# RMS-norm statistics for the two post-mixer norms: wide row sums through a float32r ones matmul, scratch reuse, and PE warm-up counts

A Trainium2 kernel in Tile, reviewed for correctness before it was run.

## The reference

~~~python
import math
import jax, jax.numpy as jnp
from jax import lax
import numpy as np
D_MODEL = 2048
BATCH = 1
SEQ = 256
DEPTH = 2
N_A_LAYERS = DEPTH // 2
N_B_LAYERS = DEPTH - N_A_LAYERS
GLA_HEADS = 4
GLA_KEY_DIM = D_MODEL // 2
GLA_VAL_DIM = D_MODEL
GLA_DK = GLA_KEY_DIM // GLA_HEADS
GLA_DV = GLA_VAL_DIM // GLA_HEADS
GATE_RANK = 16
GATE_NORMALIZER = 16.0
GLA_CHUNK = 64
GLA_IN_DIM = 2 * GLA_KEY_DIM + 2 * GLA_VAL_DIM + GATE_RANK
ATT_HEADS = 16
HEAD_DIM = D_MODEL // ATT_HEADS
WINDOWS = (128, 512, 2048)
DILATIONS = (1, 4, 16)
N_BRANCH = 3
ATT_BLOCK = 128
D_FF = 5632
CONV_WIDTH = 3
EPS = 1e-6
kernel_name = "yoco_gla_dilated_swa_convglu"
def rmsnorm(x, g):
    x32 = x.astype(jnp.float32)
    y = x32 * lax.rsqrt(jnp.mean(x32 * x32, axis=-1, keepdims=True) + EPS)
    return (y * g.astype(jnp.float32)).astype(x.dtype)
def alibi_slopes(n):
    def pow2_slopes(m):
        start = 2.0 ** (-8.0 / m)
        return [start ** (i + 1) for i in range(m)]
    if math.log2(n).is_integer():
        s = pow2_slopes(n)
    else:
        c = 2 ** math.floor(math.log2(n))
        s = pow2_slopes(c) + pow2_slopes(2 * c)[0::2][: n - c]
    return jnp.asarray(np.array(s, dtype=np.float32))
def gla_mixer(h, w_in, w_a2, b_a2, head_norm, w_out):
    bsz, s_len, _ = h.shape
    n_chunks = s_len // GLA_CHUNK
    f32 = jnp.float32
    proj = h @ w_in
    q, k, v, r, a = jnp.split(
        proj, [GLA_KEY_DIM, 2 * GLA_KEY_DIM, 2 * GLA_KEY_DIM + GLA_VAL_DIM,
               2 * GLA_KEY_DIM + 2 * GLA_VAL_DIM], axis=-1)
    log_alpha = jax.nn.log_sigmoid((a @ w_a2 + b_a2).astype(f32)) / GATE_NORMALIZER
    def chunks(t, hd):
        return t.astype(f32).reshape(bsz, n_chunks, GLA_CHUNK, GLA_HEADS, hd).transpose(1, 0, 3, 2, 4)
    qc = chunks(q, GLA_DK) * (GLA_DK ** -0.5)
    kc = chunks(k, GLA_DK)
    vc = chunks(v, GLA_DV)
    cum = jnp.cumsum(chunks(log_alpha, GLA_DK), axis=3)
    last = cum[:, :, :, -1:, :]
    q_dec = qc * jnp.exp(cum)
    k_inv = kc * jnp.exp(-cum)
    k_to_end = kc * jnp.exp(last - cum)
    causal = jnp.tril(jnp.ones((GLA_CHUNK, GLA_CHUNK), dtype=bool))
    scores = jnp.where(causal, jnp.einsum('nbhtk,nbhsk->nbhts', q_dec, k_inv), 0.0)
    o_intra = jnp.einsum('nbhts,nbhsv->nbhtv', scores, vc)
    def step(state, xs):
        q_n, k_n, v_n, dec_n = xs
        o_n = jnp.einsum('bhtk,bhkv->bhtv', q_n, state)
        state = state * dec_n[..., None] + jnp.einsum('bhsk,bhsv->bhkv', k_n, v_n)
        return state, o_n
    state0 = jnp.zeros((bsz, GLA_HEADS, GLA_DK, GLA_DV), f32)
    _, o_inter = lax.scan(step, state0, (q_dec, k_to_end, vc, jnp.exp(last[:, :, :, 0, :])))
    o = (o_intra + o_inter).transpose(1, 0, 3, 2, 4).reshape(bsz, s_len, GLA_HEADS, GLA_DV)
    o = rmsnorm(o, head_norm)
    gate = jax.nn.silu(r.astype(f32)).reshape(bsz, s_len, GLA_HEADS, GLA_DV)
    o = (o * gate).reshape(bsz, s_len, GLA_VAL_DIM).astype(h.dtype)
    return o @ w_out
def to_dilated(t, d):
    bsz, s_len, nh, e = t.shape
    return t.reshape(bsz, s_len // d, d, nh, e).transpose(0, 2, 1, 3, 4)
def n_blocks(sub_len):
    return -(-sub_len // ATT_BLOCK)
def to_query_blocks(t, d):
    td = to_dilated(t, d)
    bsz, _, sub_len, nh, e = td.shape
    nb = n_blocks(sub_len)
    td = jnp.pad(td, ((0, 0), (0, 0), (0, nb * ATT_BLOCK - sub_len), (0, 0), (0, 0)))
    return td.reshape(bsz, d, nb, ATT_BLOCK, nh, e)
def to_key_blocks(t, d):
    td = to_dilated(t, d)
    bsz, _, sub_len, nh, e = td.shape
    nb = n_blocks(sub_len)
    td = jnp.pad(td, ((0, 0), (0, 0), (ATT_BLOCK, nb * ATT_BLOCK - sub_len), (0, 0), (0, 0)))
    return td.reshape(bsz, d, nb + 1, ATT_BLOCK, nh, e)
def from_blocks(t, d, s_len):
    bsz, _, nb, _, nh, e = t.shape
    t = t.reshape(bsz, d, nb * ATT_BLOCK, nh, e)[:, :, : s_len // d]
    return t.transpose(0, 2, 1, 3, 4).reshape(bsz, s_len, nh, e)
def shared_kv(h, kv_norm, w_kv):
    bsz, s_len, _ = h.shape
    kv = rmsnorm(h, kv_norm) @ w_kv
    k, v = jnp.split(kv, 2, axis=-1)
    k = k.reshape(bsz, s_len, ATT_HEADS, HEAD_DIM)
    v = v.reshape(bsz, s_len, ATT_HEADS, HEAD_DIM)
    return [(to_key_blocks(k, d), to_key_blocks(v, d)) for d in DILATIONS]
def dilated_branch(qb, kb, vb, d, keys_back, slopes):
    nb = qb.shape[2]
    s_prev = jnp.einsum('brnqhe,brnkhe->brnhqk', qb, kb[:, :, :-1])
    s_cur = jnp.einsum('brnqhe,brnkhe->brnhqk', qb, kb[:, :, 1:])
    s = jnp.concatenate([s_prev, s_cur], axis=-1).astype(jnp.float32) * (HEAD_DIM ** -0.5)
    qa = jnp.arange(ATT_BLOCK)
    kc = jnp.arange(2 * ATT_BLOCK)
    j = qa[:, None] - kc[None, :] + ATT_BLOCK
    key_sub = jnp.arange(nb)[:, None] * ATT_BLOCK - ATT_BLOCK + kc[None, :]
    valid = ((j >= 0) & (j <= keys_back))[None] & (key_sub >= 0)[:, None, :]
    alibi = -slopes[:, None, None] * (j * d).astype(jnp.float32)[None]
    s = jnp.where(valid[None, None, :, None], s + alibi[None, None, None], -jnp.inf)
    m = jnp.max(s, axis=-1, keepdims=True)
    p = jnp.exp(s - m)
    l = jnp.sum(p, axis=-1, keepdims=True)
    o = (jnp.einsum('brnhqk,brnkhe->brnqhe', p[..., :ATT_BLOCK], vb[:, :, :-1])
         + jnp.einsum('brnhqk,brnkhe->brnqhe', p[..., ATT_BLOCK:], vb[:, :, 1:]))
    o = o / l.transpose(0, 1, 2, 4, 3, 5)
    lse = (m + jnp.log(l)).transpose(0, 1, 2, 4, 3, 5)
    return o, lse
def dilated_mixer(h, kv_blocks, w_q, w_out):
    bsz, s_len, _ = h.shape
    q = (h @ w_q).reshape(bsz, s_len, N_BRANCH, ATT_HEADS, HEAD_DIM)
    slopes = alibi_slopes(ATT_HEADS)
    outs, lses = [], []
    for g in range(N_BRANCH):
        d = DILATIONS[g]
        kb, vb = kv_blocks[g]
        o, lse = dilated_branch(to_query_blocks(q[:, :, g], d), kb, vb, d, WINDOWS[g] // d, slopes)
        outs.append(from_blocks(o, d, s_len))
        lses.append(from_blocks(lse, d, s_len))
    w = jax.nn.softmax(jnp.stack(lses, axis=0), axis=0)
    o = jnp.sum(w * jnp.stack(outs, axis=0), axis=0)
    return o.reshape(bsz, s_len, ATT_HEADS * HEAD_DIM).astype(h.dtype) @ w_out
def conv_glu(h, w_up, conv_w, conv_b, w_down):
    u, g = jnp.split(h @ w_up, 2, axis=-1)
    gp = jnp.pad(g, ((0, 0), (CONV_WIDTH - 1, 0), (0, 0)))
    g = conv_w[0] * gp[:, :-2] + conv_w[1] * gp[:, 1:-1] + conv_w[2] * gp[:, 2:] + conv_b
    return (jax.nn.gelu(g, approximate=False) * u) @ w_down
def setup_inputs(seed: int = 0) -> dict:
    key = jax.random.key(seed)
    ks = jax.random.split(key, 17)
    f32 = jnp.float32
    def nrm(k, shape, fan_in):
        return jax.random.normal(k, shape, f32) * (fan_in ** -0.5)
    def gain(k, shape):
        return 1.0 + 0.02 * jax.random.normal(k, shape, f32)
    return {
        "x": jax.random.normal(ks[0], (BATCH, SEQ, D_MODEL), f32),
        "attn_norm": gain(ks[1], (DEPTH, D_MODEL)),
        "gla_w_in": nrm(ks[2], (N_A_LAYERS, D_MODEL, GLA_IN_DIM), D_MODEL),
        "gla_w_a2": nrm(ks[3], (N_A_LAYERS, GATE_RANK, GLA_KEY_DIM), GATE_RANK),
        "gla_b_a2": 0.1 * jax.random.normal(ks[4], (N_A_LAYERS, GLA_KEY_DIM), f32),
        "gla_head_norm": gain(ks[5], (N_A_LAYERS, GLA_DV)),
        "gla_w_out": nrm(ks[6], (N_A_LAYERS, GLA_VAL_DIM, D_MODEL), GLA_VAL_DIM),
        "kv_norm": gain(ks[7], (D_MODEL,)),
        "w_kv": nrm(ks[8], (D_MODEL, 2 * ATT_HEADS * HEAD_DIM), D_MODEL),
        "dsa_w_q": nrm(ks[9], (N_B_LAYERS, D_MODEL, N_BRANCH * ATT_HEADS * HEAD_DIM), D_MODEL),
        "dsa_w_out": nrm(ks[10], (N_B_LAYERS, ATT_HEADS * HEAD_DIM, D_MODEL), ATT_HEADS * HEAD_DIM),
        "ffn_norm": gain(ks[11], (DEPTH, D_MODEL)),
        "ffn_w_up": nrm(ks[12], (DEPTH, D_MODEL, 2 * D_FF), D_MODEL),
        "ffn_conv_w": nrm(ks[13], (DEPTH, CONV_WIDTH, D_FF), CONV_WIDTH),
        "ffn_conv_b": 0.02 * jax.random.normal(ks[14], (DEPTH, D_FF), f32),
        "ffn_w_down": nrm(ks[15], (DEPTH, D_FF, D_MODEL), D_FF),
        "final_norm": gain(ks[16], (D_MODEL,)),
    }
def reference(x, attn_norm, gla_w_in, gla_w_a2, gla_b_a2, gla_head_norm, gla_w_out,
              kv_norm, w_kv, dsa_w_q, dsa_w_out, ffn_norm, ffn_w_up, ffn_conv_w,
              ffn_conv_b, ffn_w_down, final_norm):
    h = x
    kv_blocks = None
    for i in range(DEPTH):
        if i < N_A_LAYERS:
            h = h + gla_mixer(rmsnorm(h, attn_norm[i]), gla_w_in[i], gla_w_a2[i], gla_b_a2[i],
                              gla_head_norm[i], gla_w_out[i])
        else:
            if i == N_A_LAYERS:
                kv_blocks = shared_kv(h, kv_norm, w_kv)
            j = i - N_A_LAYERS
            h = h + dilated_mixer(rmsnorm(h, attn_norm[i]), kv_blocks, dsa_w_q[j], dsa_w_out[j])
        h = h + conv_glu(rmsnorm(h, ffn_norm[i]), ffn_w_up[i], ffn_conv_w[i], ffn_conv_b[i],
                         ffn_w_down[i])
    return rmsnorm(h, final_norm)
_drawn_inputs = setup_inputs
def setup_inputs(seed=0):
    import zlib
    import numpy as np
    out = dict(_drawn_inputs(seed))
    spreads = {}
    factors = {'gla_head_norm': 4.28,
     'kv_norm': 7.868,
     'ffn_norm': 2.849,
     'ffn_conv_b': 4.137,
     'final_norm': 2.907}
    for name, (base, spread) in spreads.items():
        noise = np.random.default_rng([zlib.crc32(name.encode()), seed]).standard_normal(out[name].shape)
        drawn = base * np.exp(spread * noise) if base else spread * noise
        out[name] = __import__('jax').numpy.asarray(drawn.astype(out[name].dtype))
    for name, factor in factors.items():
        out[name] = (out[name] * factor).astype(out[name].dtype)
    return out
~~~

## The kernel before

This version passed the check below.

~~~python
import itertools
from contextlib import ExitStack
import concourse.bass as bass
from concourse import mybir
from concourse.masks import make_identity
from concourse._compat import with_exitstack
F32 = mybir.dt.float32
F32R = mybir.dt.float32r
AF = mybir.ActivationFunctionType
ALU = mybir.AluOpType
AX = mybir.AxisListType
PSUM = bass.MemoryType.PSUM
P = 128
D = 2048
KT = D // P
T = 256
DEPTH = 2
GH = 4
GK = 1024
GV = 2048
DK = GK // GH
DV = GV // GH
RANK = 16
GNORM = 16.0
CH = 64
AH = 16
HD = 128
NBR = 3
DILATIONS = (1, 4, 16)
KEYS_BACK = 128
DFF = 5632
FFT = DFF // P
EPS = 1e-6
NEG = -1.0e30
C2 = 2
LOOK = 5
DOWN_GROUPS = ((0, 3), (3, 6), (6, 9), (9, 11))
G_ATT0, G_FFN0, G_KV, G_ATT1, G_FFN1, G_HN, G_CONV = 0, 16, 32, 48, 64, 80, 84
PK_COLS = G_CONV + 2 * 4 * FFT
def slopes():
    import numpy as np
    start = 2.0 ** (-8.0 / AH)
    return [float(np.float32(start ** (i + 1))) for i in range(AH)]
class Tasks:
    def __init__(self):
        self.now = 0
        self.seq = 0
        self.todo = []
    def later(self, chunks, fn):
        self.seq += 1
        self.todo.append((self.now + chunks, self.seq, fn))
    def tick(self):
        while True:
            due = sorted(t for t in self.todo if t[0] <= self.now)
            if not due:
                break
            self.todo.remove(due[0])
            due[0][2]()
        self.now += 1
class Weights:
    def __init__(self, tc, pool, order, tasks):
        self.tc = tc
        self.nc = tc.nc
        self.pool = pool
        self.order = order
        self.tasks = tasks
        self.ready = []
        self.raw = []
        self.used = 0
    def load(self):
        i = len(self.raw)
        key, src, r0, c0 = self.order[i]
        v = src[r0 : r0 + 2 * C2 * P, c0 : c0 + 512].rearrange("(k p) n -> p k n", p=P)
        if i % 2 == 0:
            self.pair = self.pool.tile([P, 2 * C2, 512], F32, tag="raw", name=f"raw{i}", bufs=3)
        t = self.pair
        if i == 0:
            for k in range(C2):
                self.nc.sync.dma_start(t[:, k, :], v[:, k, :])
        elif i < 4:
            k = C2 * (i % 2)
            v = src[r0 : r0 + C2 * P, c0 : c0 + 512].rearrange("(k p) n -> p k n", p=P)
            self.nc.sync.dma_start(t[:, k : k + C2, :], v)
        else:
            self.nc.sync.dma_start(t, v)
            self.raw.append(t[:, :C2, :])
            self.raw.append(t[:, C2:, :])
            return
        self.raw.append(t[:, C2 * (i % 2) : C2 * (i % 2) + C2, :])
    def split(self):
        i = len(self.ready)
        raw = self.raw[i]
        wh = self.pool.tile([P, C2, 512], F32R, tag="wh", name=f"wh{i}", bufs=4)
        wl = self.pool.tile([P, C2, 512], F32R, tag="wl", name=f"wl{i}", bufs=4)
        if i < KT // C2:
            keep = self.tc.keep_in_program_order
            for k in range(C2):
                for n in self.operand(C2 * i + k):
                    keep(n)
                keep(self.nc.scalar.activation(wh[:, k, :], raw[:, k, :], AF.Copy))
                keep(self.nc.vector.tensor_sub(
                    wl[:, k, :], raw[:, k, :], wh[:, k, :].bitcast(F32)
                ))
            keep(self.keep_x(C2 * i))
        else:
            a = self.nc.scalar.activation(wh, raw, AF.Copy)
            v = self.nc.vector.tensor_sub(wl, raw, wh.bitcast(F32))
            if i < KT // C2 + 4:
                self.tc.keep_in_program_order(a)
                self.tc.keep_in_program_order(v)
        self.raw[i] = None
        self.ready.append((wh, wl))
    def between(self, n):
        self.transposes(n + 1)
        if n + 1 < KT // C2:
            self.split()
    def get(self, key):
        self.tasks.tick()
        assert self.order[self.used][0] == key, (self.order[self.used][0], key)
        n = self.used
        if n == 0:
            self.transposes(0)
        while len(self.raw) < min(n + LOOK, len(self.order)):
            self.load()
        while len(self.ready) < min(n + (1 if n < KT // C2 - 1 else 3), len(self.order)):
            self.split()
        w = self.ready[n]
        self.ready[n] = None
        self.used += 1
        return w
@with_exitstack
def trunk_kernel(ctx, tc, x, pk, w_a, wa2b, w_in, w_gout, w_kv, w_q, w_aout, w_up, w_down,
                 fnorm, tri_in, dist_in, out):
    nc = tc.nc
    S = ctx.enter_context
    const = S(tc.tile_pool(name="const", bufs=1))
    small = S(tc.tile_pool(name="small", bufs=2))
    xpool = S(tc.tile_pool(name="xpool", bufs=32))
    wpool = S(tc.tile_pool(name="wpool", bufs=4))
    acc = S(tc.tile_pool(name="acc", bufs=6, space=PSUM))
    misc = S(tc.tile_pool(name="misc", bufs=2, space=PSUM))
    order = []
    def plan(key, src, r0, nkt, c0):
        for k in range(0, nkt, C2):
            order.append(((key, c0, r0 + k * P), src, r0 + k * P, c0))
    for j in range(2):
        plan("in", w_in, 0, KT, GK + 512 * j)
    for j in range(4):
        plan("in", w_in, 0, KT, 2 * GK + 512 * j)
    for j in range(2):
        plan("in", w_in, 0, KT, 512 * j)
    for j in range(4):
        plan("in", w_in, 0, KT, 2 * GK + GV + 512 * j)
    out_parts = [(j, 0, KT) for j in range(4)]
    late_parts = [(0, 0, 12), (1, 0, 12), (0, 12, KT), (1, 12, KT), (2, 0, KT), (3, 0, KT)]
    for j, k0, k1 in out_parts:
        plan("gout", w_gout, k0 * P, k1 - k0, 512 * j)
    def plan_ffn(l):
        for g0, g1 in DOWN_GROUPS:
            for i in range(g0, g1):
                plan(f"up{l}", w_up[l], 0, KT, DFF + 512 * i)
                plan(f"up{l}", w_up[l], 0, KT, 512 * i)
            for j in range(4):
                plan(f"down{l}", w_down[l], 512 * g0, 4 * (g1 - g0), 512 * j)
    plan_ffn(0)
    for j in range(8):
        plan("kv", w_kv, 0, KT, 512 * j)
    for j in range(4):
        for b in range(NBR):
            plan("q", w_q, 0, KT, D * b + 512 * j)
    for j, k0, k1 in late_parts:
        plan("aout", w_aout, k0 * P, k1 - k0, 512 * j)
    plan_ffn(1)
    tasks = Tasks()
    later = tasks.later
    W = Weights(tc, wpool, order, tasks)
    ident = const.tile([P, P], F32, name="ident")
    make_identity(nc, ident)
    pks = const.tile([P, PK_COLS], F32, name="pks")
    nc.scalar.dma_start(pks[:, :G_CONV], pk[:, :G_CONV])
    ones = const.tile([P, P], F32, name="ones")
    nc.vector.memset(ones, 1.0)
    epsc = const.tile([P, 1], F32, name="epsc")
    nc.vector.memset(epsc, EPS)
    warm = const.tile([P, 1], F32, name="warm")
    nc.scalar.activation(warm, epsc, AF.Sqrt)
    pw = misc.tile([P, 512], F32, tag="m", name="pw")
    def warm_up(n):
        for _ in range(n):
            tc.keep_in_program_order(
                nc.tensor.matmul(pw[:, :P], ones, ones, start=True, stop=True)
            )
    warm_up(5)
    hT = const.tile([P, KT, T], F32, name="hT")
    def newton_rsqrt(dst, ss, n, inv, name):
        v = small.tile([P, n], F32, tag=f"nv{n}", name=name + "v")
        s = small.tile([P, n], F32, tag=f"ns{n}", name=name + "s")
        nc.scalar.activation(s, ss, AF.Sqrt, bias=epsc, scale=inv)
        nc.vector.tensor_scalar(v, ss, inv, EPS, ALU.mult, ALU.add)
        nc.vector.reciprocal(dst, s)
        if n == 1:
            nc.vector.scalar_tensor_tensor(s, dst, v, dst, ALU.mult, ALU.mult)
        else:
            nc.vector.tensor_mul(s, dst, dst)
            nc.vector.tensor_mul(s, s, v)
        nc.vector.tensor_scalar(s, s, -0.5, 1.5, ALU.mult, ALU.add)
        nc.vector.tensor_mul(dst, dst, s)
    class Norm:
        def __init__(self, name):
            self.name = name
            self.acc = None
            self.rb = self.rt = None
        def add(self, k):
            sq = small.tile([P, 2, T], F32, tag="sq", name=f"{self.name}sq{k}", bufs=2)
            nc.scalar.activation(sq, hT[:, k : k + 2, :], AF.Square)
            if self.acc is None:
                self.acc = sq
            else:
                nc.vector.tensor_add(self.acc, self.acc, sq)
        def sums(self):
            ps = misc.tile([P, 512], F32, tag="m", name=self.name + "ps")
            for h in range(2):
                for a in range(2):
                    nc.tensor.matmul(
                        ps[:, h : h + 1], self.acc[:, a, h * P : (h + 1) * P], ones[:, 0:1],
                        start=(a == 0), stop=(a == 1),
                    )
            self.root(ps[:, :2])
        def root(self, ss):
            self.rt = small.tile([P, 2], F32, tag="rt", name=self.name + "rt")
            newton_rsqrt(self.rt, ss, 2, 1.0 / D, self.name)
            self.dg = []
            for h in range(2):
                dg = small.tile([P, P], F32, tag="dg", name=f"{self.name}dg{h}", bufs=2)
                nc.vector.tensor_scalar(dg, ident, self.rt[:, h : h + 1], None, ALU.mult)
                self.dg.append(dg)
        def spread(self):
            pb = misc.tile([P, 512], F32, tag="m", name=self.name + "pb")
            for h in range(2):
                nc.tensor.matmul(
                    pb[:, h * P : (h + 1) * P], ones, self.dg[h], start=True, stop=True
                )
            self.rb = small.tile([P, T], F32, tag="rb", name=self.name + "rb")
            nc.scalar.activation(self.rb, pb[:, :T], AF.Copy)
        def schedule(self):
            later(1, self.sums)
            later(3, self.spread)
    def split_scaled(dst, src, gain):
        a = nc.scalar.activation(dst[:, 0, :], src, AF.Copy, scale=gain)
        v = nc.vector.scalar_tensor_tensor(
            dst[:, 1, :], src, gain, dst[:, 0, :].bitcast(F32), ALU.mult, ALU.subtract
        )
        return a, v
    def make_x(k, goff, name):
        t = xpool.tile([P, 2, T], F32R, tag="x", name=f"{name}{k}")
        split_scaled(t, hT[:, k, :], pks[:, goff + k : goff + k + 1])
        return t
    def proj_t(key, xs, c0, r0, evac, first=False, k0=0, k1=None):
        k1 = len(xs) if k1 is None else k1
        ps = [acc.tile([P, 512], F32, tag="a", name=f"pt_{key}_{c0}_{r0}_{i}") for i in range(4)]
        for k in range(k0, k1, C2):
            wh, wl = W.get((key, c0, r0 + (k - k0) * P))
            pin = tc.keep_in_program_order if first else lambda n: n
            def high(i, kk):
                pin(nc.tensor.matmul(
                    ps[i], wh[:, kk, i * P : (i + 1) * P],
                    xs[k + kk].rearrange("p a t -> p (a t)"), start=k + kk == k0, stop=False,
                ))
            def low(i, kk):
                pin(nc.tensor.matmul(
                    ps[i][:, T:], wl[:, kk, i * P : (i + 1) * P], xs[k + kk][:, 0, :],
                    start=False, stop=k + kk == k1 - 1,
                ))
            if first:
                for kk in range(C2):
                    for i in range(4):
                        if (i, kk) == (0, 1):
                            W.between(k // C2)
                        high(i, kk)
                        low(i, kk)
            else:
                for i in range(4):
                    for part in (high, low):
                        for kk in range(C2):
                            part(i, kk)
        for i in range(4):
            evac(i, ps[i][:, :T], ps[i][:, T:])
    def proj_last(key, xs, c0, r0, evac):
        nkt = len(xs)
        ws = [W.get((key, c0, r0 + k * P)) for k in range(0, nkt, C2)]
        for h, n0, n1 in ((0, 0, 512), (1, 0, 256), (1, 256, 512)):
            ps = acc.tile([P, 512], F32, tag="a", name=f"pl_{key}_{c0}_{r0}_{h}_{n0}")
            pv = ps[:, : n1 - n0]
            hs = slice(h * P, (h + 1) * P)
            for k in range(nkt):
                wh, wl = ws[k // C2]
                wh, wl = wh[:, k % C2, n0:n1], wl[:, k % C2, n0:n1]
                nc.tensor.matmul(pv, xs[k][:, 0, hs], wh, start=(k == 0), stop=False)
                nc.tensor.matmul(pv, xs[k][:, 0, hs], wl, start=False, stop=False)
                nc.tensor.matmul(pv, xs[k][:, 1, hs], wh, start=False, stop=(k == nkt - 1))
            evac(h, pv, n0, n1)
    def proj_n(key, xs, c0, r0, evac):
        nkt = len(xs)
        ps = [acc.tile([P, 512], F32, tag="a", name=f"pn_{key}_{c0}_{r0}_{i}") for i in range(2)]
        for k in range(0, nkt, C2):
            wh, wl = W.get((key, c0, r0 + k * P))
            for h in range(2):
                for kk in range(C2):
                    xk = xs[k + kk]
                    st, sp = k + kk == 0, k + kk == nkt - 1
                    hs = slice(h * P, (h + 1) * P)
                    nc.tensor.matmul(ps[h], xk[:, 0, hs], wh[:, kk, :], start=st, stop=False)
                    nc.tensor.matmul(ps[h], xk[:, 0, hs], wl[:, kk, :], start=False, stop=False)
                    nc.tensor.matmul(ps[h], xk[:, 1, hs], wh[:, kk, :], start=False, stop=sp)
        for h in range(2):
            evac(h, ps[h])
    def combine(pool, hi, lo, scale, dst, name, bufs=3):
        t = pool.tile([P, T], F32, tag="cmb", name=name, bufs=bufs)
        nc.scalar.activation(t, lo, AF.Copy)
        nc.vector.tensor_add(t, t, hi)
        nc.vector.tensor_mul(dst, t, scale)
    def residual(j, i, hi, lo):
        b = 4 * j + i
        nc.vector.tensor_add(hT[:, b, :], hT[:, b, :], hi)
        nc.vector.tensor_add(hT[:, b, :], hT[:, b, :], lo)
    def gla():
        g = ExitStack()
        pool = g.enter_context(tc.tile_pool(name="gla", bufs=1))
        xtok = pool.tile([P, 2, D], F32, tag="xv", name="xtok")
        xv = x.rearrange("(h p) d -> p h d", p=P)
        ssx = pool.tile([P, 2, 4], F32, name="ssx")
        norm = Norm("n0")
        xs = [None] * KT
        def load_x(k):
            nc.sync.dma_start(xtok[:, :, k * P : (k + 2) * P], xv[:, :, k * P : (k + 2) * P])
        for n in range(4):
            load_x(2 * n)
            W.load()
        load_x(8)
        load_x(10)
        W.load()
        load_x(12)
        load_x(14)
        keep = tc.keep_in_program_order
        xps = {}
        def transpose_x(k):
            ps = (misc if k % 4 == 0 else acc).tile(
                [P, 512], F32, tag="m" if k % 4 == 0 else "a", name=f"xt{k}"
            )
            for kk in range(2):
                for h in range(2):
                    keep(nc.tensor.transpose(
                        ps[:, kk * T + h * P : kk * T + (h + 1) * P],
                        xtok[:, h, (k + kk) * P : (k + kk + 1) * P],
                        ident,
                    ))
            xps[k] = ps
        def transposes(n):
            if n == 0:
                transpose_x(0)
                warm_up(3)
            else:
                for k in (2, 4) if n == 1 else (2 * n + 2,):
                    if k < KT:
                        transpose_x(k)
        def operand(k):
            xs[k] = xpool.tile([P, 2, T], F32R, tag="x", name=f"x0_{k}")
            ps = xps[k - k % 2][:, (k % 2) * T : (k % 2 + 1) * T]
            return split_scaled(xs[k], ps, pks[:, G_ATT0 + k : G_ATT0 + k + 1])
        def keep_x(k):
            return nc.scalar.activation(
                hT[:, k : k + 2, :].rearrange("p k t -> p (k t)"), xps[k], AF.Copy
            )
        W.transposes, W.operand, W.keep_x = transposes, operand, keep_x
        def squares(k):
            for h in range(2):
                sq = small.tile([P, 512], F32, tag="sq", name=f"xsq{k}{h}", bufs=2)
                keep(nc.scalar.activation(
                    sq, xtok[:, h, k * P : (k + 4) * P], AF.Square,
                    accum_out=ssx[:, h, k // 4 : k // 4 + 1],
                ))
        wa = pool.tile([P, KT, RANK], F32, name="wa")
        wa2 = []
        tri = pool.tile([P, P], F32, name="tri")
        kT = pool.tile([P, 8, T], F32, name="kT")
        eT = pool.tile([P, 8, T], F32, name="eT")
        el = pool.tile([P, 8, 4], F32, name="el")
        a_tok = pool.tile([P, 2, RANK], F32, name="a_tok")
        aT = pool.tile([RANK + 1, T], F32, name="aT")
        st = {}
        ls = {}
        e2 = {}
        def load_consts():
            nc.gpsimd.dma_start(wa, w_a)
            for c in range(2):
                t = pool.tile([P, 512], F32, tag="t2", name=f"wa2{c}", bufs=8)
                nc.gpsimd.dma_start(t[: RANK + 1, :], wa2b[:, c * 512 : (c + 1) * 512])
                wa2.append(t)
            nc.gpsimd.dma_start(tri, tri_in)
            nc.gpsimd.dma_start(pks[:, G_CONV:], pk[:, G_CONV:])
        def gain_a():
            nc.vector.tensor_mul(
                wa, wa, pks[:, G_ATT0 : G_ATT0 + KT].unsqueeze(2).to_broadcast([P, KT, RANK])
            )
            nc.vector.memset(aT, 1.0)
        def stats():
            sst = small.tile([P, 2], F32, tag="sst", name="sst0")
            for h in range(2):
                nc.vector.reduce_sum(sst[:, h : h + 1], ssx[:, h, :], axis=AX.X)
            norm.root(sst)
        def gate_a(h, q):
            if h == 0 and q == 0:
                st["pa"] = misc.tile([P, 512], F32, tag="m", name="pa")
            for k in range(4 * q, 4 * q + 4):
                nc.tensor.matmul(
                    st["pa"][:, 64 * h : 64 * h + RANK],
                    hT[:, k, h * P : (h + 1) * P],
                    wa[:, k, :],
                    start=(k == 0),
                    stop=(k == KT - 1),
                )
            if q == 3:
                nc.vector.tensor_scalar(
                    a_tok[:, h, :], st["pa"][:, 64 * h : 64 * h + RANK], norm.rt[:, h : h + 1],
                    None, ALU.mult,
                )
        def gate_t():
            pat = misc.tile([P, 512], F32, tag="m", name="pat")
            for h in range(2):
                nc.tensor.transpose(pat[:RANK, h * P : (h + 1) * P], a_tok[:, h, :], ident)
            nc.vector.tensor_copy(aT[:RANK, :], pat[:RANK, :T])
        def gate_z(c):
            for h in range(2):
                pz = misc.tile([P, 512], F32, tag="m", name=f"pz{h}{c}")
                nc.tensor.matmul(
                    pz, aT[:, h * P : (h + 1) * P], wa2[c][: RANK + 1, :],
                    start=True, stop=True,
                )
                t = pool.tile([P, 512], F32, tag="t2", name=f"ab{h}{c}", bufs=8)
                z = pool.tile([P, 512], F32, tag="t2", name=f"ls{h}{c}", bufs=8)
                nc.scalar.activation(t, pz, AF.Abs)
                nc.vector.tensor_scalar(z, pz, 0.0, None, ALU.min)
                ls[h, c] = z, t
        def gate_exp():
            for z, t in ls.values():
                keep(nc.scalar.activation(t, t, AF.Exp, scale=-1.0))
        def gate_ln():
            for z, t in ls.values():
                keep(nc.scalar.activation(t, t, AF.Ln, bias=ones[:, 0:1]))
                nc.vector.tensor_sub(z, z, t)
        def decay(jp):
            pc = misc.tile([P, 512], F32, tag="m", name=f"cum{jp}")
            for jj in range(2):
                c, o = divmod((2 * jp + jj) * P, 512)
                for h in range(2):
                    nc.tensor.matmul(
                        pc[:, jj * T + h * P : jj * T + (h + 1) * P],
                        ls[h, c][0][:, o : o + P], tri, start=True, stop=True,
                    )
            nc.scalar.activation(
                eT[:, 2 * jp : 2 * jp + 2, :].rearrange("p j t -> p (j t)"), pc, AF.Exp
            )
            t = pool.tile([P, 512], F32, tag="t2", name=f"e2{jp}", bufs=8)
            nc.scalar.activation(t, pc, AF.Exp, scale=-1.0)
            nc.vector.tensor_copy(
                el[:, 2 * jp : 2 * jp + 2, :], eT[:, 2 * jp : 2 * jp + 2, CH - 1 :: CH]
            )
            v = kT[:, 2 * jp : 2 * jp + 2, :].rearrange("p j t -> p (j t)")
            nc.vector.tensor_mul(v, v, t)
        later(5, load_consts)
        for n in range(4):
            later(8 + n, lambda n=n: squares(4 * n))
        later(13, stats)
        later(13, gain_a)
        later(15, norm.spread)
        for n in range(8):
            later(14 + n, lambda n=n: gate_a(n // 4, n % 4))
        later(22, gate_t)
        later(24, lambda: gate_z(0))
        later(25, lambda: gate_z(1))
        later(27, gate_exp)
        later(29, gate_ln)
        for jp in range(4):
            later(32 + 2 * jp, lambda jp=jp: decay(jp))
        def k_evac(j):
            def f(i, hi, lo):
                b = 4 * j + i
                nc.scalar.activation(kT[:, b, :], lo, AF.Copy)
                nc.vector.tensor_add(kT[:, b, :], kT[:, b, :], hi)
                later(10 if j == 0 else 5, lambda: nc.vector.tensor_mul(kT[:, b, :], kT[:, b, :], norm.rb))
            return f
        proj_t("in", xs, GK, 0, k_evac(0), first=True)
        proj_t("in", xs, GK + 512, 0, k_evac(1))
        V = pool.tile([P, 2, GV], F32, tag="xv", name="V")
        for j in range(4):
            def v_evac(h, ps, j=j):
                nc.scalar.activation(
                    V[:, h, 512 * j : 512 * (j + 1)], ps, AF.Copy, scale=norm.rt[:, h : h + 1]
                )
            proj_n("in", xs, 2 * GK + 512 * j, 0, v_evac)
        def q_evac(j):
            def f(i, hi, lo):
                b = 4 * j + i
                t = pool.tile([P, T], F32, tag="cmb", name=f"qc{b}", bufs=3)
                nc.scalar.activation(t, lo, AF.Copy)
                nc.vector.tensor_add(t, t, hi)
                nc.vector.scalar_tensor_tensor(t, t, DK ** -0.5, norm.rb, ALU.mult, ALU.mult)
                nc.vector.tensor_mul(eT[:, b, :], eT[:, b, :], t)
            return f
        sT = {}
        keys = {}
        def scores(hd):
            js = slice(2 * hd, 2 * hd + 2)
            kv = kT[:, js, :]
            def elb(n, w):
                return el[:, js, n : n + 1].to_broadcast([P, 2, w])
            e0 = pool.tile([P, 2, CH], F32, tag="dk1", name=f"e0_{hd}")
            e1 = pool.tile([P, 2, P], F32, tag="dk2", name=f"e1_{hd}")
            e2_ = pool.tile([P, 2, CH], F32, tag="dk3", name=f"e2_{hd}")
            q2 = pool.tile([P, 2, P], F32, tag="dk4", name=f"q2_{hd}")
            nc.vector.tensor_mul(e0, kv[:, :, 0:CH], elb(0, CH))
            nc.vector.tensor_mul(e1[:, :, :CH], e0, elb(1, CH))
            nc.vector.tensor_mul(e1[:, :, CH:], kv[:, :, CH : 2 * CH], elb(1, CH))
            nc.vector.tensor_mul(e2_, kv[:, :, 2 * CH : 3 * CH], elb(2, CH))
            nc.vector.tensor_copy(q2[:, :, :CH], eT[:, js, 2 * CH : 3 * CH])
            nc.vector.tensor_mul(q2[:, :, CH:], eT[:, js, 3 * CH :], elb(2, CH))
            keys[hd] = e0, e1, e2_, q2
        def scores_mm(hd):
            e0, e1, e2_, q2 = keys.pop(hd)
            js = slice(2 * hd, 2 * hd + 2)
            ps = misc.tile([P, 512], F32, tag="m", name=f"sc{hd}")
            k, q = kT[:, js, :], eT[:, js, :]
            parts = [
                (P, 0, k[:, :, :P], q[:, :, :P]),
                (CH, CH, e0, q[:, :, CH : 2 * CH]),
                (P, P, e1, q2),
                (P, 2 * P, k[:, :, P:], q[:, :, P:]),
                (CH, 2 * P + CH, e2_, q[:, :, 3 * CH :]),
            ]
            for rows, off, lh, rh in parts:
                n = rh.shape[2]
                for a in range(2):
                    nc.tensor.matmul(
                        ps[:rows, off : off + n], lh[:, a, :], rh[:, a, :],
                        start=(a == 0), stop=(a == 1),
                    )
            s = kT[:, js, :].rearrange("p j t -> p (j t)")[:, :384]
            nc.scalar.activation(s, ps[:, :384], AF.Copy)
            nc.gpsimd.affine_select(
                out=s[:, :T], in_=s[:, :T], pattern=[[1, T]], compare_op=ALU.is_ge,
                fill=0.0, base=0, channel_multiplier=-1,
            )
            nc.gpsimd.affine_select(
                out=s[:, T:], in_=s[:, T:], pattern=[[1, P]], compare_op=ALU.is_ge,
                fill=0.0, base=0, channel_multiplier=-1,
            )
            sT[hd] = s
        for j in range(2):
            proj_t("in", xs, 512 * j, 0, q_evac(j))
            for n in range(2):
                later(3 + 3 * n, lambda hd=2 * j + n: scores(hd))
                later(5 + 3 * n, lambda hd=2 * j + n: scores_mm(hd))
        os_ = [None] * KT
        heads = {}
        def head_o(hd):
            vs = slice(DV * hd, DV * (hd + 1))
            s = sT[hd]
            ss = small.tile([P, 2], F32, tag="hss", name=f"hss{hd}")
            ons = []
            for h in range(2):
                po = misc.tile([P, 512], F32, tag="m", name=f"o{hd}{h}")
                if h == 0:
                    nc.tensor.matmul(po, s[:, 0:P], V[:, 0, vs], start=True, stop=True)
                else:
                    nc.tensor.matmul(po, s[:, P:T], V[:, 0, vs], start=True, stop=False)
                    nc.tensor.matmul(po, s[:, T:], V[:, 1, vs], start=False, stop=True)
                on = pool.tile([P, 512], F32, tag="t2", name=f"on{hd}{h}", bufs=8)
                sq = small.tile([P, 512], F32, tag="sq", name=f"hsq{hd}{h}", bufs=2)
                nc.scalar.activation(on, po, AF.Copy)
                nc.scalar.activation(sq, on, AF.Square, accum_out=ss[:, h : h + 1])
                ons.append(on)
            rh = small.tile([P, 2], F32, tag="hrs", name=f"hrs{hd}")
            newton_rsqrt(rh, ss, 2, 1.0 / DV, f"hn{hd}")
            heads[hd] = ons, rh
        def head_t(hd, c2):
            ons, rh = heads[hd]
            pt = misc.tile([P, 512], F32, tag="m", name=f"ot{hd}{c2}")
            for cc in range(2):
                c = 2 * c2 + cc
                for h in range(2):
                    nc.tensor.transpose(
                        pt[:, cc * T + h * P : cc * T + (h + 1) * P],
                        ons[h][:, c * P : (c + 1) * P], ident,
                    )
            for cc in range(2):
                c = 2 * c2 + cc
                t = xpool.tile([P, 2, T], F32R, tag="x", name=f"go{hd}{c}")
                split_scaled(t, pt[:, cc * T : (cc + 1) * T], pks[:, G_HN + c : G_HN + c + 1])
                os_[4 * hd + c] = t
        for hd in range(GH):
            def r_evac(h, ps, hd=hd):
                ons, rh = heads[hd]
                t = pool.tile([P, 512], F32, tag="t2", name=f"gate{hd}{h}", bufs=8)
                nc.scalar.activation(t, ps, AF.Silu, scale=norm.rt[:, h : h + 1])
                nc.vector.scalar_tensor_tensor(
                    ons[h], ons[h], rh[:, h : h + 1], t, ALU.mult, ALU.mult
                )
            later(2, lambda hd=hd: head_o(hd))
            proj_n("in", xs, 2 * GK + GV + 512 * hd, 0, r_evac)
            later(2, lambda hd=hd: head_t(hd, 0))
            later(3, lambda hd=hd: head_t(hd, 1))
        phase.append(g)
        return os_
    def out_proj(key, os_, nrm, goff, xname, parts):
        norm = Norm(nrm)
        xs = []
        for j, k0, k1 in parts:
            def f(i, hi, lo, j=j, k1=k1):
                residual(j, i, hi, lo)
                if k1 == KT:
                    xs.append(make_x(4 * j + i, goff, xname))
                    if i % 2 == 1:
                        norm.add(4 * j + i - 1)
            proj_t(key, os_, 512 * j, k0 * P, f, k0=k0, k1=k1)
        norm.schedule()
        if phase:
            phase.pop().close()
        return norm, xs
    def ffn(l, norm, xs, last):
        f = ExitStack()
        pool = f.enter_context(tc.tile_pool(name=f"ffn{l}", bufs=1))
        cw = [G_CONV + (l * 4 + n) * FFT for n in range(4)]
        if last:
            htok = pool.tile([P, 2, D], F32, name="htok")
            fn = pool.tile([P, D], F32, name="fn")
            nc.gpsimd.dma_start(fn, fnorm.partition_broadcast(P))
            def to_tok(k, h):
                pt = misc.tile([P, 512], F32, tag="m", name=f"ht{k}{h}")
                for kk in range(4):
                    nc.tensor.transpose(
                        pt[:, kk * P : (kk + 1) * P], hT[:, k + kk, h * P : (h + 1) * P], ident
                    )
                nc.scalar.activation(htok[:, h, k * P : (k + 4) * P], pt, AF.Copy)
            for n in range(8):
                later(5 + 2 * n, lambda n=n: to_tok(4 * (n // 2), n % 2))
            ssf = pool.tile([P, 2, 5], F32, name="ssf")
            ov = out.rearrange("(h p) d -> p h d", p=P)
            def finish(h, n):
                sst = pool.tile([P, 1], F32, name=f"sst{h}")
                rf = pool.tile([P, 1], F32, name=f"rf{h}")
                nc.vector.reduce_sum(sst, ssf[:, h, :n], axis=AX.X)
                newton_rsqrt(rf, sst, 1, 1.0 / D, f"fin{h}")
                for j in range(4):
                    hv = htok[:, h, 512 * j : 512 * (j + 1)]
                    if j % 2 == 0:
                        nc.vector.tensor_scalar(hv, hv, rf, None, ALU.mult)
                    else:
                        nc.scalar.activation(hv, hv, AF.Copy, scale=rf)
                    nc.sync.dma_start(ov[:, h, 512 * j : 512 * (j + 1)], hv)
            nxt = None
            nxs = None
        else:
            nxt = Norm(f"nn{l}")
            nxs = []
        for gi, (g0, g1) in enumerate(DOWN_GROUPS):
            acts = []
            for i in range(g0, g1):
                ges = []
                def g_evac(ii, hi, lo, i=i, ges=ges):
                    ff = 4 * i + ii
                    gp = pool.tile([P, T + 2], F32, tag="gp", name=f"gp{l}_{ff}", bufs=4)
                    nc.gpsimd.memset(gp[:, 0:2], 0.0)
                    combine(pool, hi, lo, norm.rb, gp[:, 2:], f"gc{l}_{ff}", bufs=4)
                    c = pool.tile([P, T], F32, tag="ge", name=f"ge{l}_{ff}", bufs=10)
                    w = [pks[:, o + ff : o + ff + 1] for o in cw]
                    def conv():
                        nc.vector.tensor_scalar(c, gp[:, 2:], w[2], w[3], ALU.mult, ALU.add)
                        nc.vector.scalar_tensor_tensor(c, gp[:, 1 : T + 1], w[1], c, ALU.mult, ALU.add)
                        nc.vector.scalar_tensor_tensor(c, gp[:, 0:T], w[0], c, ALU.mult, ALU.add)
                        nc.scalar.activation(c, c, AF.Gelu)
                        nc.vector.tensor_mul(c, c, norm.rb)
                    later(1 + ii, conv)
                    ges.append(c)
                def u_evac(ii, hi, lo, i=i, ges=ges):
                    ff = 4 * i + ii
                    t = pool.tile([P, T], F32, tag="cmb", name=f"uc{l}_{ff}", bufs=4)
                    nc.scalar.activation(t, lo, AF.Copy)
                    nc.vector.tensor_add(t, t, hi)
                    nc.vector.tensor_mul(t, t, ges[ii])
                    a = xpool.tile([P, 2, T], F32R, tag="x", name=f"act{l}_{ff}")
                    nc.scalar.activation(a[:, 0, :], t, AF.Copy)
                    nc.vector.tensor_sub(a[:, 1, :], t, a[:, 0, :].bitcast(F32))
                    acts.append(a)
                proj_t(f"up{l}", xs, DFF + 512 * i, 0, g_evac)
                proj_t(f"up{l}", xs, 512 * i, 0, u_evac)
            final = gi == len(DOWN_GROUPS) - 1
            if final and last:
                later(4, lambda: nc.scalar.activation(warm, epsc, AF.Sqrt))
            for j in range(4):
                if not last:
                    def d_evac(i, hi, lo, j=j):
                        residual(j, i, hi, lo)
                        if final:
                            b = 4 * j + i
                            nxs.append(make_x(b, G_KV, "xkv"))
                            if i % 2 == 1:
                                nxt.add(b - 1)
                    proj_t(f"down{l}", acts, 512 * j, 512 * g0, d_evac)
                else:
                    def t_evac(h, ps, n0=0, n1=512, j=j):
                        c0, c1 = 512 * j + n0, 512 * j + n1
                        hv = htok[:, h, c0:c1]
                        nc.vector.tensor_add(hv, hv, ps)
                        if final:
                            n = j + (n0 > 0)
                            junk = small.tile([P, 512], F32, tag="sq", name=f"fj{h}{n}", bufs=2)
                            nc.scalar.activation(
                                junk[:, : c1 - c0], hv, AF.Square, accum_out=ssf[:, h, n : n + 1]
                            )
                            nc.vector.tensor_mul(hv, hv, fn[:, c0:c1])
                            if c1 == D:
                                finish(h, n + 1)
                    if final and j == 3:
                        proj_last(f"down{l}", acts, 512 * j, 512 * g0, t_evac)
                    else:
                        proj_n(f"down{l}", acts, 512 * j, 512 * g0, t_evac)
        if nxt is not None:
            nxt.schedule()
        f.close()
        return nxt, nxs
    def attention(norm, xkv):
        a = ExitStack()
        pool = a.enter_context(tc.tile_pool(name="att", bufs=1))
        sl = slopes()
        dist = pool.tile([P, NBR, T], F32, name="dist")
        nc.gpsimd.dma_start(dist, dist_in)
        rbs = pool.tile([P, T], F32, name="rbs")
        later(5, lambda: nc.vector.tensor_scalar(rbs, norm.rb, HD ** -0.5, None, ALU.mult))
        KTt = pool.tile([P, AH, T], F32, name="KTt")
        V = pool.tile([P, 2, D], F32, name="Vt")
        for j in range(4):
            def k_evac(i, hi, lo, j=j):
                combine(pool, hi, lo, norm.rb, KTt[:, 4 * j + i, :], f"akc{j}{i}", bufs=2)
            proj_t("kv", xkv, 512 * j, 0, k_evac)
        for j in range(4):
            def v_evac(h, ps, j=j):
                nc.scalar.activation(
                    V[:, h, 512 * j : 512 * (j + 1)], ps, AF.Copy, scale=norm.rt[:, h : h + 1]
                )
            proj_n("kv", xkv, D + 512 * j, 0, v_evac)
        xq = [make_x(k, G_ATT1, "xq") for k in range(KT)]
        os_ = [None] * KT
        S_ = {}
        mx = {}
        Q = {}
        def score(hd, b):
            if b == 0:
                S_[hd] = [
                    pool.tile([P, NBR, P * (h + 1)], F32, tag=f"s{h}", name=f"s{hd}{h}", bufs=4)
                    for h in range(2)
                ]
                mx[hd] = small.tile([P, 2, 2], F32, tag="mx", name=f"mx{hd}", bufs=6)
            q = Q.pop((hd, b))
            ps = misc.tile([P, 512], F32, tag="m", name=f"qk{hd}{b}")
            nc.tensor.matmul(ps[:, :P], q[:, :P], KTt[:, hd, :P], start=True, stop=True)
            nc.tensor.matmul(ps[:, P : P + T], q[:, P:], KTt[:, hd, :], start=True, stop=True)
            for h, o in ((0, 0), (1, P)):
                n = P * (h + 1)
                nc.vector.scalar_tensor_tensor(
                    S_[hd][h][:, b, :], dist[:, b, T - n :], sl[hd], ps[:, o : o + n],
                    ALU.mult, ALU.add,
                )
            if b == 1:
                for h in range(2):
                    nc.vector.reduce_max(
                        mx[hd][:, h, 0:1], S_[hd][h][:, 0:2, :].rearrange("p b n -> p (b n)"), axis=AX.X
                    )
        def softmax(hd):
            m = mx.pop(hd)
            l = small.tile([P, 2], F32, tag="l1", name=f"l{hd}", bufs=6)
            for h in range(2):
                nc.vector.reduce_max(m[:, h, 1:2], S_[hd][h][:, 2, :], axis=AX.X)
            nc.vector.tensor_tensor(m[:, :, 0], m[:, :, 0], m[:, :, 1], ALU.max)
            nc.vector.tensor_scalar(m[:, :, 0], m[:, :, 0], -1.0, None, ALU.mult)
            for h in range(2):
                sf = S_[hd][h].rearrange("p b n -> p (b n)")
                nc.scalar.activation(sf, sf, AF.Exp, bias=m[:, h, 0:1], accum_out=l[:, h : h + 1])
            nc.vector.reciprocal(l, l)
            for h in range(2):
                s = S_[hd][h]
                nc.vector.tensor_add(s[:, 0, :], s[:, 0, :], s[:, 1, :])
                nc.vector.tensor_add(s[:, 0, :], s[:, 0, :], s[:, 2, :])
                nc.vector.tensor_scalar(s[:, 0, :], s[:, 0, :], l[:, h : h + 1], None, ALU.mult)
        def weigh_t(hd):
            s0, s1 = S_[hd]
            pt = misc.tile([P, 512], F32, tag="m", name=f"pT{hd}")
            nc.tensor.transpose(pt[:, 0:P], s0[:, 0, :], ident)
            nc.tensor.transpose(pt[:, P:T], s1[:, 0, 0:P], ident)
            nc.tensor.transpose(pt[:, T : T + P], s1[:, 0, P:], ident)
            pT = s1.rearrange("p b n -> p (b n)")[:, T : T + 384]
            nc.scalar.activation(pT, pt[:, :384], AF.Copy)
        def weigh(hd):
            s1 = S_.pop(hd)[1]
            pT = s1.rearrange("p b n -> p (b n)")[:, T : T + 384]
            po = misc.tile([P, 512], F32, tag="m", name=f"ao{hd}")
            vs = slice(hd * HD, (hd + 1) * HD)
            nc.tensor.matmul(po[:, :T], V[:, 0, vs], pT[:, :T], start=True, stop=False)
            nc.tensor.matmul(po[:, P:T], V[:, 1, vs], pT[:, T:], start=False, stop=True)
            t = xpool.tile([P, 2, T], F32R, tag="x", name=f"ao_x{hd}")
            nc.scalar.activation(t[:, 0, :], po[:, :T], AF.Copy)
            nc.vector.tensor_sub(t[:, 1, :], po[:, :T], t[:, 0, :].bitcast(F32))
            os_[hd] = t
        for j in range(4):
            for b in range(NBR):
                def q_evac(i, hi, lo, j=j, b=b):
                    q = pool.tile([P, T], F32, tag="q", name=f"q{j}{b}{i}", bufs=5)
                    combine(pool, hi, lo, rbs, q, f"aqc{j}{b}{i}", bufs=2)
                    Q[4 * j + i, b] = q
                proj_t("q", xq, D * b + 512 * j, 0, q_evac)
                for i in range(4):
                    hd = 4 * j + i
                    later(1 + i, lambda hd=hd, b=b: score(hd, b))
                    if b == NBR - 1:
                        later(1 + i, lambda hd=hd: softmax(hd))
                        later(4 + i, lambda hd=hd: weigh_t(hd))
                        later(5 + i, lambda hd=hd: weigh(hd))
        phase.append(a)
        return os_
    phase = []
    go = gla()
    n1, x1 = out_proj("gout", go, "n1", G_FFN0, "x1_", out_parts)
    n2, xkv = ffn(0, n1, x1, False)
    ao = attention(n2, xkv)
    n3, x3 = out_proj("aout", ao, "n3", G_FFN1, "x3_", late_parts)
    ffn(1, n3, x3, True)
def kernel(**inputs):
    import numpy as _np
    import concourse.bacc as _bacc
    import concourse.tile as _tile
    from concourse import mybir as _mybir
    from concourse.bass_utils import run_bass_kernel_spmd as _run
    a = {k: _np.asarray(v) for k, v in inputs.items()}
    def cols(v):
        return v.reshape(-1, P).T
    parts = [cols(a["attn_norm"][0]), cols(a["ffn_norm"][0]), cols(a["kv_norm"]),
             cols(a["attn_norm"][1]), cols(a["ffn_norm"][1]), cols(a["gla_head_norm"][0])]
    for l in range(DEPTH):
        for n in range(3):
            parts.append(cols(a["ffn_conv_w"][l, n]))
        parts.append(cols(a["ffn_conv_b"][l]))
    pk = _np.concatenate(parts, axis=1)
    w_in = a["gla_w_in"][0]
    w_a = w_in[:, 2 * GK + 2 * GV :].reshape(KT, P, RANK).transpose(1, 0, 2)
    wa2b = _np.concatenate([a["gla_w_a2"][0], a["gla_b_a2"]], axis=0)
    tri = _np.zeros((P, P), _np.float32)
    for s in range(P):
        for t in range(s, (s // CH + 1) * CH):
            tri[s, t] = 1.0 / GNORM
    dist = _np.full((P, NBR, T), NEG, _np.float32)
    for b, d in enumerate(DILATIONS):
        diff = (P + _np.arange(P))[:, None] - _np.arange(T)[None, :]
        ok = (diff >= 0) & (diff % d == 0) & (diff // d <= KEYS_BACK)
        dist[:, b, :][ok] = -diff[ok]
    given = [
        ("x", a["x"][0]), ("pk", pk), ("w_a", w_a), ("wa2b", wa2b), ("w_in", w_in),
        ("w_gout", a["gla_w_out"][0]), ("w_kv", a["w_kv"]), ("w_q", a["dsa_w_q"][0]),
        ("w_aout", a["dsa_w_out"][0]), ("w_up", a["ffn_w_up"]), ("w_down", a["ffn_w_down"]),
        ("fnorm", a["final_norm"]), ("tri", tri),
        ("dist", dist),
    ]
    nc = _bacc.Bacc("TRN2", target_bir_lowering=False, num_devices=1)
    arrays, args = {}, []
    for name, v in given:
        v = _np.ascontiguousarray(v)
        arrays[f"in_{name}_dram"] = v
        args.append(nc.dram_tensor(f"in_{name}_dram", v.shape, _mybir.dt.from_np(v.dtype),
                                   kind="ExternalInput").ap())
    args.append(nc.dram_tensor("out_0_dram", (T, D), F32, kind="ExternalOutput").ap())
    with _tile.TileContext(nc) as tc:
        trunk_kernel(tc, *args)
    r = _run(nc, [arrays], core_ids=[0])
    return r.results[0]["out_0_dram"].reshape(1, T, D)
~~~

## The change

The norms that feed the two FFN blocks only need the reciprocal RMS broadcast over partitions. The change therefore gets the broadcast sum of squares from one float32r matmul with an all-ones matrix, after a high/low split that keeps fp32-level accuracy. The Newton rsqrt then runs directly on the `[P, T]` result, which removes the diagonal build and the second matmul. Its scratch comes from the existing `sq` slots so SBUF use does not grow, and the PE warm-up runs are lengthened.

~~~diff
--- before.py
+++ after.py
@@ -177,9 +177,10 @@
     ident = const.tile([P, P], F32, name="ident")
     make_identity(nc, ident)
     pks = const.tile([P, PK_COLS], F32, name="pks")
     nc.scalar.dma_start(pks[:, :G_CONV], pk[:, :G_CONV])
-    ones = const.tile([P, P], F32, name="ones")
+    ones_r = const.tile([P, P], F32R, name="ones")
+    ones = ones_r.bitcast(F32)
     nc.vector.memset(ones, 1.0)
     epsc = const.tile([P, 1], F32, name="epsc")
     nc.vector.memset(epsc, EPS)
     warm = const.tile([P, 1], F32, name="warm")
@@ -189,13 +190,17 @@
         for _ in range(n):
             tc.keep_in_program_order(
                 nc.tensor.matmul(pw[:, :P], ones, ones, start=True, stop=True)
             )
-    warm_up(5)
+    warm_up(7)
     hT = const.tile([P, KT, T], F32, name="hT")
     def newton_rsqrt(dst, ss, n, inv, name):
-        v = small.tile([P, n], F32, tag=f"nv{n}", name=name + "v")
-        s = small.tile([P, n], F32, tag=f"ns{n}", name=name + "s")
+        if n == T:
+            vs = small.tile([P, 2, T], F32, tag="sq", name=name + "vs", bufs=2)
+            v, s = vs[:, 0, :], vs[:, 1, :]
+        else:
+            v = small.tile([P, n], F32, tag=f"nv{n}", name=name + "v")
+            s = small.tile([P, n], F32, tag=f"ns{n}", name=name + "s")
         nc.scalar.activation(s, ss, AF.Sqrt, bias=epsc, scale=inv)
         nc.vector.tensor_scalar(v, ss, inv, EPS, ALU.mult, ALU.add)
         nc.vector.reciprocal(dst, s)
         if n == 1:
@@ -241,11 +246,31 @@
                     pb[:, h * P : (h + 1) * P], ones, self.dg[h], start=True, stop=True
                 )
             self.rb = small.tile([P, T], F32, tag="rb", name=self.name + "rb")
             nc.scalar.activation(self.rb, pb[:, :T], AF.Copy)
-        def schedule(self):
-            later(1, self.sums)
-            later(3, self.spread)
+        def sums_wide(self):
+            nc.vector.tensor_add(self.acc[:, 0, :], self.acc[:, 0, :], self.acc[:, 1, :])
+            t = small.tile([P, 2, T], F32R, tag="sq", name=self.name + "sp", bufs=2)
+            nc.scalar.activation(t[:, 0, :], self.acc[:, 0, :], AF.Copy)
+            nc.vector.tensor_sub(t[:, 1, :], self.acc[:, 0, :], t[:, 0, :].bitcast(F32))
+            self.parts = t
+        def roots_wide(self):
+            ps = misc.tile([P, 512], F32, tag="m", name=self.name + "pw")
+            nc.tensor.matmul(
+                ps, ones_r, self.parts.rearrange("p a t -> p (a t)"), start=True, stop=True
+            )
+            ss = self.acc[:, 0, :]
+            self.rb = small.tile([P, T], F32, tag="rb", name=self.name + "rb")
+            nc.scalar.activation(ss, ps[:, T:], AF.Copy)
+            nc.vector.tensor_add(ss, ss, ps[:, :T])
+            newton_rsqrt(self.rb, ss, T, 1.0 / D, self.name)
+        def schedule(self, wide):
+            if wide:
+                later(1, self.sums_wide)
+                later(3, self.roots_wide)
+            else:
+                later(1, self.sums)
+                later(3, self.spread)
     def split_scaled(dst, src, gain):
         a = nc.scalar.activation(dst[:, 0, :], src, AF.Copy, scale=gain)
         v = nc.vector.scalar_tensor_tensor(
             dst[:, 1, :], src, gain, dst[:, 0, :].bitcast(F32), ALU.mult, ALU.subtract
@@ -357,9 +382,9 @@
             xps[k] = ps
         def transposes(n):
             if n == 0:
                 transpose_x(0)
-                warm_up(3)
+                warm_up(9)
             else:
                 for k in (2, 4) if n == 1 else (2 * n + 2,):
                     if k < KT:
                         transpose_x(k)
@@ -621,9 +646,9 @@
                     xs.append(make_x(4 * j + i, goff, xname))
                     if i % 2 == 1:
                         norm.add(4 * j + i - 1)
             proj_t(key, os_, 512 * j, k0 * P, f, k0=k0, k1=k1)
-        norm.schedule()
+        norm.schedule(wide=True)
         if phase:
             phase.pop().close()
         return norm, xs
     def ffn(l, norm, xs, last):
@@ -724,9 +749,9 @@
                         proj_last(f"down{l}", acts, 512 * j, 512 * g0, t_evac)
                     else:
                         proj_n(f"down{l}", acts, 512 * j, 512 * g0, t_evac)
         if nxt is not None:
-            nxt.schedule()
+            nxt.schedule(wide=False)
         f.close()
         return nxt, nxs
     def attention(norm, xkv):
         a = ExitStack()
~~~

## The check

The check is the build for the chip, then a run in the instruction-level simulator with its race detector on. The run must end, and the outputs must be finite and agree with the reference within bounds. The ways it can end:

A. it passes
B. a data race: two accesses to the same memory (SBUF, PSUM or DRAM) that nothing orders, a PSUM bank conflict among them
C. a semaphore race: a wait that different increments can meet, or an increment or clear that is not ordered with a wait and can change what the wait sees
D. deadlock or hang: instructions wait on each other for ever, whether the build finds the cycle, the simulator stops, or the run times out
E. NaN or inf turns up in an output or on the way
F. wrong values: finite, but they differ from the reference by more than the check allows
G. a read of memory that was never written or still holds another tile's data, or an access out of bounds
H. the build refuses the kernel: no space, an operand or instruction that the hardware rules do not allow, or a check of the builder such as low-precision accumulation
I. the chip stops the program with an error

## The review, before the run

**Ones operand (least trusted).** `ones_r` is a F32R tile, and `ones = ones_r.bitcast(F32)` is a view of the same bytes. `nc.vector.memset(ones, 1.0)` writes it as F32, and `roots_wide` reads it as F32R in `nc.tensor.matmul(ps, ones_r, ...)`. Every other F32R operand in the kernel is written by an instruction whose output is F32R, `wh`, `wl`, `split_scaled` and `acts` among them. This is the first operand written through an F32 view.
- The value 1.0 is exact in any reduced-mantissa format, so the numbers are safe.
- Nothing is unwritten, because the memset covers all 128x128 words.
- The remaining risk is a builder rule that an F32R matmul operand must have an F32R producer. No line shown states such a rule, and the tile itself is declared F32R.
- `.bitcast(F32)` on a whole tile already occurs in `wh.bitcast(F32)`.
- The F32 users still see F32 on both matmul sides: warm-up, `sums`, `spread`, and the `Ln` bias `ones[:, 0:1]`.

**`sq` slots (bufs=2).**
- `acc` keeps one slot through `add`, and the seven later squares pass one at a time through the other. This was already so.
- In `sums_wide`, `t` takes the second slot after the last square has been added.
- In `newton_rsqrt`, `vs` is a third tile while `acc` is still live as `ss`. Its first write is the Sqrt activation, which needs `t` released.
- The only readers of `t` are `tensor_sub` and the matmul. Both come earlier, and neither depends on `vs`. So `vs` takes `t`'s slot and there is no cycle.
- No other `sq` user falls between ticks 1 and 3 of the up projection. `head_o` is done, and the next `add` or `junk` comes only in the last down group.
- All `sq` tiles are 2048 bytes per partition, so the tag does not grow.

**In-place use of `acc[:, 0, :]`.** It is summed with the other half, copied to `t[:, 0]`, and subtracted into `t[:, 1]`. It is then overwritten from `ps[:, T:]` and has `ps[:, :T]` added. All accesses go through tile views, so Tile orders the write after the reads. The tensor_add has one PSUM input; the Trainium skill's "PSUM — Partial Sum Buffer" page allows a Vector instruction only one.

**PSUM.** `ps` is `[P, 512]` fp32, exactly one bank, with one `start=True, stop=True` matmul writing all 512 columns. Tag `m` has two slots. `ps` waits on nothing that needs a later `m` tile, and it is released by the DVE add.

**Shapes and numerics.** The lhsT is `[128,128]` and the rhs is `[128, 2*256]`. The result on every partition is the column sum of high in `[:T]` and of low in `[T:]`. Adding them gives the full sum over D, because `acc` already sums the 16 blocks. The high/low residue after two roundings is far below tolerance. `inv = 1/D` and EPS are unchanged. `n == T` is 256 and cannot collide with the n=1 and n=2 calls.

**Missing `rt`.** The wide path leaves `norm.rt` as None.
- `ffn` uses only `norm.rb`.
- `attention` uses `norm.rt`, but it receives `n2` from `nxt.schedule(wide=False)`.
- `gla` sets its own `rt` through `stats`.

No caller meets None.

**Timing of `rb`.** `schedule` runs after the last out-projection. `later(1)` and `later(3)` therefore run in the second and fourth `W.get` of the first up projection. `g_evac` runs after eight chunks, so `norm.rb` exists by then. The `rb` tag has two buffers and the same sequence of tiles as before.

**Warm-up.** Counts go from 5 to 7 and from 3 to 9, all rewriting `pw[:, :P]` with `start=True` on one engine. `pw` holds one `m` slot and `xt0` the other. `pw` frees before `xt4` needs a slot, and the pinned order already puts it there.

**Names.** `n1pw`, `n1sp` and `n1vs` are new and do not clash with `pw`.

Chances: A 0.70, B 0.01, C 0.01, D 0.03, E 0.01, F 0.02, G 0.01, H 0.20, I 0.01.

Forecast: A

## The result

The version passed the check.

## An earlier try

An earlier version of this change was refused by the build:

~~~text
ValueError: Not enough space for pool "att" with 61 kb per partition, max_allocated=0 in MemoryType.SB. There was 57.6875 kb per partition left
  Pool allocated at kernel.py:756
  line 903, in kernel: trunk_kernel(tc, *args)
~~~

From that version to this one:

~~~diff
--- before.py
+++ after.py
@@ -178,10 +178,9 @@
     make_identity(nc, ident)
     pks = const.tile([P, PK_COLS], F32, name="pks")
     nc.scalar.dma_start(pks[:, :G_CONV], pk[:, :G_CONV])
-    ones = const.tile([P, P], F32, name="ones")
+    ones_r = const.tile([P, P], F32R, name="ones")
+    ones = ones_r.bitcast(F32)
     nc.vector.memset(ones, 1.0)
-    ones_r = const.tile([P, P], F32R, name="ones_r")
-    nc.vector.tensor_copy(ones_r, ones)
     epsc = const.tile([P, 1], F32, name="epsc")
     nc.vector.memset(epsc, EPS)
     warm = const.tile([P, 1], F32, name="warm")
@@ -195,9 +194,12 @@
     warm_up(7)
     hT = const.tile([P, KT, T], F32, name="hT")
     def newton_rsqrt(dst, ss, n, inv, name):
-        bufs = 2 if n < T else 1
-        v = small.tile([P, n], F32, tag=f"nv{n}", name=name + "v", bufs=bufs)
-        s = small.tile([P, n], F32, tag=f"ns{n}", name=name + "s", bufs=bufs)
+        if n == T:
+            vs = small.tile([P, 2, T], F32, tag="sq", name=name + "vs", bufs=2)
+            v, s = vs[:, 0, :], vs[:, 1, :]
+        else:
+            v = small.tile([P, n], F32, tag=f"nv{n}", name=name + "v")
+            s = small.tile([P, n], F32, tag=f"ns{n}", name=name + "s")
         nc.scalar.activation(s, ss, AF.Sqrt, bias=epsc, scale=inv)
         nc.vector.tensor_scalar(v, ss, inv, EPS, ALU.mult, ALU.add)
         nc.vector.reciprocal(dst, s)
@@ -256,7 +258,7 @@
             nc.tensor.matmul(
                 ps, ones_r, self.parts.rearrange("p a t -> p (a t)"), start=True, stop=True
             )
-            ss = small.tile([P, T], F32, tag="ssw", name=self.name + "ss", bufs=1)
+            ss = self.acc[:, 0, :]
             self.rb = small.tile([P, T], F32, tag="rb", name=self.name + "rb")
             nc.scalar.activation(ss, ps[:, T:], AF.Copy)
             nc.vector.tensor_add(ss, ss, ps[:, :T])
~~~

## Which parts matter

Each of these was run through the same check:

- the change without its part at lines 193 to 197 (from `warm_up(5)`) of the kernel before: was refused by the build ("ValueError: Not enough space for pool "att" with 61 kb per partition, max_allocated=0 in MemoryType.SB. There was 57.1875 kb per partition left /   Pool allocated at kernel.py:754 /   line 901, in kernel: trunk_kernel(tc, *args)")

## Why

**SBUF space decides it, and the margin is thin.** The pool `att` needs 61 KiB per partition, and the earlier try left 57.6875. That try held these extra tiles per partition:
- a separate `ones_r` `[P, P]`: 0.5 KiB
- `nv256` and `ns256` at `bufs=1`: 2 KiB
- `ssw`: 1 KiB

Together they are 3.5 KiB. Taking them out gives 57.6875 + 3.5 = 61.1875 KiB, which is 0.1875 KiB above the need.

The run without the `newton_rsqrt` branch agrees. There `n == T` falls back to two tags of 1 KiB with the pool's two buffers each, so 4 KiB. 61.1875 − 4 = 57.1875, the figure in that refusal.

By this count each saving was needed. Keeping only a separate `ones_r` would have left 60.6875 KiB, and keeping only `ssw` 60.1875 KiB. Neither variant was run alone.

**The reuse that pays for the space causes no slot deadlock.** Tag `sq` has `bufs=2`. In code order, `self.acc` holds one slot. `t` in `sums_wide` takes the other, and its last reader is the matmul in `roots_wide`. `vs` comes next, and its first write is the Sqrt activation.

That activation reads `ss`, which depends on `nc.vector.tensor_add(ss, ss, ps[:, :T])`, which depends on that matmul. The holder `t` is therefore free of readers before the waiter `vs` can start. `vs` is two halves of one 2048-byte tile, so one slot is enough. A second live scratch tile in `sq`, while `acc` still serves as `ss`, would have waited on `acc`, whose own release needs that scratch (not run).

**Overwriting `acc`.** `ss = self.acc[:, 0, :]` is written only from `ps`. The matmul behind `ps` needs both halves of `t`, and both readers of the summed `acc[:, 0, :]` produce those halves. The write cannot overtake them.

**The ones operand.** `ones = ones_r.bitcast(F32)` is a view of the same tile, so the one memset fills every word that either view reads. The build accepted an F32R matmul operand filled through an F32 view. 1.0 loses nothing to rounding.

**Sums.** The single matmul writes 512 fp32 columns, one whole bank, with `start=True, stop=True`. High sums land in `[:T]` and low sums in `[T:]`, and both are added back. Dropping the low half would have left only the sums of the rounded high parts; whether the bounds would catch that was not run.

**Callers.** The wide path never sets `rt`. `attention` indexes `norm.rt`, and it gets `n2` from `nxt.schedule(wide=False)`. Passing `wide=True` there would have left None to be indexed in `v_evac` while the kernel is traced (not run). `ffn` reads only `norm.rb`, which is made in the fourth `W.get` after `schedule`, while the first `g_evac` comes after the eighth.

**Warm-up.** Both batches rewrite `pw[:, :P]`. The last batch is traced before `xt4`, the next user of tag `m`.

**Not settled.** No run shows any gain from the longer warm-up, how near the outputs are to their bounds, or what the F32R format keeps.

## On a chip

The extra warm-up matmuls aim at the PE clock gate, which the Trainium skill's "TensorE: Matmul & The Clock Gate" describes as driven by a free-running activity window, so their benefit has to be timed on a chip. Nothing shown tells whether a chip's F32R matmul and Sqrt table give the same digits as the simulator; the code guards these two with the high/low split and the Newton step.

## The review in hindsight

The forecast was right. Its strongest step was the `sq` slot trace: "Both come earlier, and neither depends on `vs`. So `vs` takes `t`'s slot and there is no cycle." The caller check, "No caller meets None.", closed another real hazard.

There is one gap. On space, the review stops at "so the tag does not grow", which is right. It never says that the change as a whole adds no SBUF bytes to the version before, which passed, and it put its doubt about the build on the rule for F32R producers. The two refusals shown were both about space, in `att`, and the counts put the passing version only 0.1875 KiB per partition above the need. The sizes of `nv256`, `ns256` and a second ones tile can be read from their shapes and `bufs`. The exact free space appears only in the tool's messages.

## What to carry to other kernels

When a helper written for `[P, 2]` scratch is called at `[P, 256]`, work out bytes times `bufs` for every tag it creates, because the refusal can appear at a much later pool: here 4 KiB of scratch made `att` fail. When scratch is moved into an existing tag to save space, list the live tiles of that tag at each first write, and check that the last reader of the tile being replaced does not depend on the new one. Two refusals with exact figures let the remaining margin be computed; do so before adding another constant.
